# A change to a kernel

A Trainium2 kernel in raw Bass. Each change is traced through the code before it is run; then its result is given, and at the end why.

## The inputs

From the reference program:

~~~python
D_MODEL = 1024
BATCH = 1
SEQ = 256
DEPTH = 2
GRID_W = 64
N_MEM = 256
HEAD_DIM = 64
NORM_EPS = 1e-6
MEM_HEADS = 4
MEM_DIM = MEM_HEADS * HEAD_DIM
MIX_DIM = D_MODEL - MEM_DIM
NA_HEADS = MIX_DIM // HEAD_DIM
NA_WIN_H = 8
NA_WIN_W = 16
NA_QBLK_W = 16
NA_KBLK_W = NA_QBLK_W + NA_WIN_W
NA_IN = 3 * MIX_DIM + MEM_DIM
GLA_HEADS = 4
GLA_DK = MIX_DIM // 2 // GLA_HEADS
GLA_DV = MIX_DIM // GLA_HEADS
GLA_GATE_RANK = 16
GLA_TAU = 16.0
GLA_CHUNK = 64
GLA_IN = 2 * GLA_HEADS * GLA_DK + 2 * MIX_DIM + 2 * GLA_GATE_RANK + MEM_DIM
N_GROUPS = 4
EXPERTS_PER_GROUP = 8
N_EXPERTS = N_GROUPS * EXPERTS_PER_GROUP
TOP_K = 2
EXPERT_FF = 512
MOE_BLOCK = 256
N_NA_LAYERS = (DEPTH + 1) // 2
N_GLA_LAYERS = DEPTH // 2
kernel_name = "hybrid_na_gla_hmoe_encoder"
_drawn_inputs = setup_inputs
def setup_inputs(seed: int = 0) -> dict:
    key = jax.random.key(seed)
    ks = jax.random.split(key, 21)
    nrm = lambda k, shape, s: jax.random.normal(k, shape, jnp.float32) * s
    D = D_MODEL
    return {
        "x": nrm(ks[0], (BATCH, SEQ, D), 1.0),
        "mem": nrm(ks[1], (BATCH, N_MEM, D), 1.0),
        "mem_norm": 1.0 + nrm(ks[2], (D,), 0.02),
        "final_norm": 1.0 + nrm(ks[3], (D,), 0.02),
        "norm_mix": 1.0 + nrm(ks[4], (DEPTH, D), 0.02),
        "norm_ffn": 1.0 + nrm(ks[5], (DEPTH, D), 0.02),
        "w_mem_kv": nrm(ks[6], (DEPTH, D, 2 * MEM_DIM), D ** -0.5),
        "w_out": nrm(ks[7], (DEPTH, D, D), D ** -0.5),
        "na_w_in": nrm(ks[8], (N_NA_LAYERS, D, NA_IN), D ** -0.5),
        "na_rpb": nrm(ks[9], (N_NA_LAYERS, NA_HEADS, 2 * NA_WIN_H - 1, 2 * NA_WIN_W - 1), 0.1),
        "gla_w_in": nrm(ks[10], (N_GLA_LAYERS, D, GLA_IN), D ** -0.5),
        "gla_gate_up": nrm(ks[11], (N_GLA_LAYERS, 2, GLA_GATE_RANK, GLA_HEADS * GLA_DK), GLA_GATE_RANK ** -0.5),
        "gla_gate_bias": nrm(ks[12], (N_GLA_LAYERS, 2, GLA_HEADS * GLA_DK), 0.1),
        "gla_out_norm": 1.0 + nrm(ks[13], (N_GLA_LAYERS, GLA_DV), 0.02),
        "moe_w_group": nrm(ks[14], (DEPTH, D, N_GROUPS), D ** -0.5),
        "moe_b_group": nrm(ks[15], (DEPTH, N_GROUPS), 0.01),
        "moe_w_router": nrm(ks[16], (DEPTH, D, N_EXPERTS), D ** -0.5),
        "moe_b_router": nrm(ks[17], (DEPTH, N_EXPERTS), 0.01),
        "moe_w1": nrm(ks[18], (DEPTH, N_EXPERTS, D, EXPERT_FF), D ** -0.5),
        "moe_w3": nrm(ks[19], (DEPTH, N_EXPERTS, D, EXPERT_FF), D ** -0.5),
        "moe_w2": nrm(ks[20], (DEPTH, N_EXPERTS, EXPERT_FF, D), EXPERT_FF ** -0.5),
    }
def setup_inputs(seed=0):
    import zlib
    import numpy as np
    out = dict(_drawn_inputs(seed))
    spreads = {}
    factors = {'mem_norm': 8.0,
     'final_norm': 27.043,
     'moe_b_group': 29.672,
     'na_rpb': 4.206,
     'gla_gate_up': 4.6,
     'gla_gate_bias': 8.0,
     'gla_out_norm': 31.44,
     'moe_b_router': 8.0,
     'norm_ffn': 2.672}
    for name, (base, spread) in spreads.items():
        noise = np.random.default_rng([zlib.crc32(name.encode()), seed]).standard_normal(out[name].shape)
        drawn = base * np.exp(spread * noise) if base else spread * noise
        out[name] = __import__('jax').numpy.asarray(drawn.astype(out[name].dtype))
    for name, factor in factors.items():
        out[name] = (out[name] * factor).astype(out[name].dtype)
    return out
~~~

## The kernel

This version passes the check below. Parts that the changes do not touch are left out, as marked.

~~~python
from contextlib import ExitStack
import concourse.bass as bass
from concourse import mybir
F32 = mybir.dt.float32
I32 = mybir.dt.int32
ALU = mybir.AluOpType
ACT = mybir.ActivationFunctionType
AX_X = mybir.AxisListType.X
P = 128
D = 1024
T = 256
TT = T // P
# ... lines 13 to 15 left out
DH = 64
MIX = 768
NPAIR = 6
MPAIR = 2
# ... lines 20 to 24 left out
NE = NG * EG
FF = 512
E4 = 4
CAP = 32
NQ = NE // E4
SELS = 2 * NQ + 2
FILLS = 12
SLOT = 4096
SLOTS = 10
XSLOTS = 8
PAIRS = NQ // 2
KV_AT = 3
ORDER = ((1, 2, 3, 4, 5, 7, 8, 0, 6, 9), (3, 9, 0, 1, 2, 7, 8, 4, 6, 5))
# ... lines 38 to 66 left out
def build(nc, x, mem, mem_norm, final_norm, norm_mix, norm_ffn, w_mem_kv, w_out, na_w_in, na_rpb, gla_w_in,
          gla_gate_up, gla_gate_bias, gla_out_norm, moe_w_group, moe_b_group, moe_w_router, moe_b_router,
          moe_w1, moe_w3, moe_w2, consts, out):
    with ExitStack() as ctx:
        def sb(name, shape, dt=F32):
            return ctx.enter_context(nc.sbuf_tensor(name, shape, dt))
        def sem(name):
            return ctx.enter_context(nc.semaphore(name))
# ... lines 75 to 82 left out
        xres = sb("xres", [P, TT, D])
        xs = sb("xs", [P, TT, D])
        kTm1 = sb("kTm1", [P, MPAIR, T])
        vm1 = sb("vm1", [P, TT, MPAIR * P])
        st = sb("st", [P, 96])
        scrap = sb("scrap", [P, 2])
# ... lines 89 to 91 left out
        eps = sb("eps", [P, 1])
# ... lines 93 to 105 left out
        ps = ctx.enter_context(nc.psum_tensor("ps", [P, 8, 512], F32))
# ... lines 107 to 143 left out
        ppos = cut(work, 0, TT, NE + E4)
# ... lines 145 to 147 left out
        selwT = cut(work, 672, TT, P)
# ... lines 149 to 152 left out
        yb = cut(work, 3488, D)
# ... lines 154 to 167 left out
        pposx = cut(work, 4600, TT, NE + E4)
        mem_tokens = cut(ring, 9 * SLOT + 2048, TT, D)
        fin = cut(ring, 5 * SLOT, TT, D)
        fnorm = cut(tail, 0, D)
        sqj = cut(ring, 5 * SLOT, 2 * D)
        def norm_src(i):
            return mem_tokens if i == 0 else xres
# ... lines 175 to 180 left out
        s_fn = sem("final_norm_in")
        s_out = sem("out_written")
        ring_in = [sem(f"ring_in{i}") for i in range(SLOTS)]
# ... lines 184 to 190 stand in the diff
        n_xs = sem("scaled")
        n_tr = sem("transposed")
        n_hT = sem("normed")
# ... lines 194 to 224 left out
        rt_mm = [sem(f"logits{i}") for i in range(2)]
        rt_d = [sem(f"exp_in{i}") for i in range(2)]
        rt_e = [sem(f"exp_out{i}") for i in range(2)]
# ... lines 228 to 237 stand in the diff
                self.selT_mm = sem(f"selT_mm_{tag}")
                self.picked = sem(f"picked_{tag}")
                self.picked_sb = sem(f"picked_rows_{tag}")
                self.gathered = sem(f"gathered_{tag}")
                self.xsel_ready = sem(f"xsel_ready_{tag}")
                self.selwT_ready = sem(f"selwT_ready_{tag}")
# ... lines 244 to 248 left out
                self.down_half = sem(f"down_first_half_{tag}")
                self.yb_ready = sem(f"yb_ready_{tag}")
                self.scattered = sem(f"scattered_{tag}")
                self.added = sem(f"added_{tag}")
        PRE0 = 10
        B1 = PRE0 + NQ * FILLS + 1
        PRE1 = B1 + 10
        def rows(w, c0, c1):
# ... lines 257 to 262 stand in the diff
        win0, win1 = na_w_in[0], gla_w_in[0]
        kv_slot = ORDER[0][KV_AT * FILLS % SLOTS]
        kvw = [region(0, 0, 512, KC), region(kv_slot, 0, 512, KC)]
# ... lines 266 to 269 left out
        wow = [[region(0, 0, D, 4), region(6, 0, D, 4)], [region(6, 0, D, 4), region(4, 0, D, 4)]]
# ... lines 271 to 277 left out
        landed_kv0 = (ring_in[0], 16)
        landed_v = (ring_in[1], 16)
        landed_qk = [(ring_in[3 + q], 32) for q in range(NPAIR // 2)]
        landed_wo0 = [(ring_in[0], 32), (ring_in[6], 16)]
        for slot, n in ((0, 2), (1, 1), (3, 2), (4, 2), (5, 2), (6, 1)):
            count[slot] += 16 * n
        def expert_fills(l, n_fills, pre):
            slots, there = [], []
            for n in range(n_fills):
                slot = ORDER[l][n % SLOTS]
# ... lines 288 to 296 left out
        for slot, n in ((6, 2), (3, 8), (9, 4), (0, 1), (4, 1)):
# ... lines 298 to 304 left out
        first, more = Quads("first"), Quads("more")
        class Main:
# ... lines 307 to 309 left out
            def fill(self, pair, n):
                return self.slots[n], self.there[n]
            def used(self, pair, n):
                return self.pre + n
        class Extra:
            def __init__(self):
                self.sig, self.ring_in, self.ring_used = more, more_in, more_used
            def fill(self, pair, n):
                slot = n % XSLOTS
                return slot, pair * (LAPS * 16) + (n // XSLOTS + 1) * 16
            def used(self, pair, n):
                return pair * (2 * FILLS) + (XSLOTS + n)
        more_in, more_used = [sem(f"more_in{i}") for i in range(XSLOTS)], sem("more_used")
        main = [Main(fills0, there0, PRE0), Main(fills1, there1, PRE1)]
        extra = Extra()
        def first_fill(l, g):
            return g * FILLS + (l == 0 and g >= KV_AT)
        w1v = [moe_w1[l].rearrange("e (p k) f -> p e (k f)", k=KC) for l in range(2)]
        w3v = [moe_w3[l].rearrange("e (p k) f -> p e (k f)", k=KC) for l in range(2)]
        w2v = [moe_w2[l].rearrange("e (p j) n -> p e (j n)", j=4) for l in range(2)]
# ... lines 330 to 348 left out
        def _(sp):
            sp.dma_start(mem_tokens, mem[0].rearrange("(a p) d -> p a d", p=P)).then_inc(s_mem, 16)
            sp.dma_start(xres[:], x[0].rearrange("(a p) d -> p a d", p=P)).then_inc(s_x, 16)
            def free(l, n):
                if n < SLOTS:
                    sp.wait_ge(*(free0, free1)[l][main[l].slots[n]])
                else:
                    sp.wait_ge(ring_used, main[l].used(0, n - SLOTS + 1))
            def load(rn, slot, l, g, f, sliced):
                w, i = f // 4, f % 4
                whole = (w1v, w3v, w2v)[w][l]
                if w in sliced:
                    dst = slot_view(slot).rearrange("p (e n) -> p e n", e=E4)
                    src = whole[:, bass.ds(g * E4, E4), i * 1024:i * 1024 + 1024]
                else:
                    dst = slot_view(slot).unsqueeze(1)
                    src = whole[:, bass.ds(g * E4 + i, 1), :]
                sp.dma_start(dst, src).then_inc(rn.ring_in[slot], 16)
            def further(l, n0):
                sp.wait_ge(rt_n[l], 1)
                lo, hi = rounds(sp, l)
                with sp.If(hi > lo):
                    sp.wait_ge(ring_used, main[l].used(0, n0))
                    with sp.Fori(lo, hi) as r:
                        with sp.Fori(0, PAIRS) as pair:
                            for s in range(2):
                                for f in range(FILLS):
                                    n = s * FILLS + f
# ... lines 377 to 383 stand in the diff
                    n0 = first_fill(l, g)
                    if g == NQ - 1:
                        further(l, n0)
                    if l == 0 and g == KV_AT:
                        free(0, n0 - 1)
# ... lines 389 to 400 stand in the diff
            sp.dma_start(kvw[0][:, :, 0:256], rows(w_mem_kv[0], 0, 256)).then_inc(ring_in[0], 16)
            sp.dma_start(kvw[0][:, :, 256:512], rows(w_mem_kv[0], 256, 512)).then_inc(s_memv, 16)
            sp.dma_start(vmqw0, rows(win0, 2 * MIX, 3 * MIX + 256)).then_inc(ring_in[1], 16)
            for q in range(NPAIR // 2):
                for t in range(2):
                    c0 = t * MIX + q * 2 * P
                    sp.dma_start(qkw2[q][t], rows(win0, c0, c0 + 2 * P)).then_inc(ring_in[3 + q], 16)
                if q == 0:
                    for r in range(2):
                        for i in range(NA_DR):
                            src = bass.AP(tensor=na_rpb.tensor,
                                          offset=na_rpb.offset + (i + 5 - r) * RPB_W + 15 - (GRID - 1),
                                          ap=[[1, GRID], [RPB_H * RPB_W, 2 * NPAIR], [1, GRID]])
                            sp.dma_start(rpbt[64 * r:64 * r + 64, :, i, :], src).then_inc(s_rpb, 16)
            sp.dma_start(wow[0][1], wo_src[0][1]).then_inc(ring_in[6], 16)
            sp.wait_ge(s_gup0, 1)
            for dst, src in small_loads():
                sp.dma_start(dst, src).then_inc(s_small, 16)
# ... lines 419 to 421 left out
            sp.wait_ge(ring_used, 1)
            sp.dma_start(wow[0][0], wo_src[0][0]).then_inc(ring_in[0], 16)
            experts(0)
            def last_use(slot):
                n = max(i for i in range(len(fills0)) if fills0[i] == slot)
                return PRE0 + n + 1
            sp.wait_ge(ring_used, last_use(6))
            sp.dma_start(rw1, rows(win1, 3 * MIX, 3 * MIX + 288)).then_inc(ring_in[6], 16)
            sp.wait_ge(ring_used, max(last_use(3), last_use(9)))
            for t in range(2):
                for j in range(3):
                    slot = 3 if 3 * t + j < 4 else 9
                    for c0, w0, n in ((0, j * DK, DK), (DK, 3 * DK + 32 * j, 32)):
                        sp.dma_start(qkw1[t][j][:, :, c0:c0 + n],
                                     rows(win1, t * HG * DK + w0, t * HG * DK + w0 + n)).then_inc(ring_in[slot], 16)
            sp.wait_ge(ring_used, max(last_use(0), last_use(1), last_use(2)))
            sp.dma_start(vgw1, rows(win1, MIX, 3 * MIX)).then_inc(ring_in[0], 16)
            sp.wait_ge(ring_used, last_use(4))
            sp.dma_start(wow[1][1], wo_src[1][1]).then_inc(ring_in[4], 16)
# ... lines 441 to 447 stand in the diff
        def _(pool):
            nc.gpsimd.memset(gup[:], 0.0).then_inc(s_gup0, 1)
            pool.wait_ge(s_cst, 16)
# ... lines 451 to 454 left out
            pool.wait_ge(first.added, NQ * 4)
# ... lines 456 to 461 left out
        def _(pe):
            def arrived(a):
                pe.wait_ge(*a)
            def keep_warm(n, bank):
                for _ in range(n):
                    pe.matmul(ps[:, bank, :], ident, cst[:, 0:512], start=True, stop=True)
# ... lines 468 to 475 left out
            def mem_kv(l):
# ... lines 477 to 479 left out
                else:
                    slot, there = main[0].fill(0, KV_AT * FILLS)
                    pe.wait_ge(ring_in[slot], there)
# ... lines 483 to 493 left out
                t.then_inc(ring_used, 1)
# ... lines 495 to 535 left out
            def route(l):
                rb = RTB[l]
                keep_warm(1, rb + 1)
                logits(l, 1).then_inc(rt_mm[l], 1)
                keep_warm(7, rb + 1)
                pe.wait_ge(rt_m[l], 1)
                pe.matmul(ps[:, rb + 1, 0:NE], tri, msk[:, 0, :], start=True, stop=True)
                pe.matmul(ps[:, rb + 1, NE:2 * NE], ones, msk[:, 0, :], start=True, stop=False)
# ... lines 544 to 549 stand in the diff
                    for a in range(TT):
                        t = pe.matmul(ps[:, half, :], sel[:, a].rearrange("p e s -> p (e s)"),
                                      xs[:, a, half * 512:half * 512 + 512], start=a == 0, stop=a == TT - 1)
                    t.then_inc(rn.sig.picked, 1)
                pe.wait_ge(rn.sig.sel_ready, sel_count + 1)
                for a in range(TT):
                    t = pe.transpose(ps[:, 2, a * P:(a + 1) * P], selw[:, a].rearrange("p e s -> p (e s)"), ident)
                t.then_inc(rn.sig.selT_mm, 1)
                pe.wait_ge(rn.sig.picked_sb, c * 2 + 2)
                for k in range(KC):
                    t = pe.transpose(ps[:, k // 4, (k % 4) * P:(k % 4) * P + P], xrow[:, k::KC], ident)
                t.then_inc(rn.sig.gathered, 1)
                def landed(f):
                    slot, there = rn.fill(pair, n0 + f)
                    pe.wait_ge(rn.ring_in[slot], there)
                    return slot_view(slot)
# ... lines 566 to 568 left out
                def down(j, half, e, w):
                    return pe.matmul(ps[32 * e:32 * e + 32, 6 + half, :], actT[:, j, 32 * e:32 * e + 32], w,
                                     start=j == 0, stop=j == 3, tile_position=(0, 32 * e))
                for m in range(2):
                    if m in sliced:
                        for f in range(4):
                            if m == 0 and f % 2 == 0:
                                pe.wait_ge(rn.sig.xsel_ready, c * 2 + f // 2 + 1)
                            w = landed(4 * m + f)
                            for kk in range(2):
                                for e in range(E4):
                                    o = e * 1024 + kk * FF
                                    t = up(m, 2 * f + kk, e, w[:, o:o + FF])
                            t.then_inc(rn.ring_used, 1)
                        continue
                    ws = [landed(4 * m + e) for e in range(E4)]
                    for k in range(KC):
                        if m == 0 and k % 4 == 0:
                            pe.wait_ge(rn.sig.xsel_ready, c * 2 + k // 4 + 1)
                        for e in range(E4):
                            t = up(m, k, e, ws[e][:, k * FF:k * FF + FF])
                            if k == KC - 1:
                                t.then_inc(rn.ring_used, 1)
                pe.wait_ge(rn.sig.act_ready, c + 1)
                for j in range(4):
                    t = pe.transpose(ps[:, 3, j * P:(j + 1) * P], act[:, j::4], ident)
# ... lines 595 to 634 stand in the diff
                with pe.If(hi > lo):
                    with pe.Fori(lo, hi) as r:
                        with pe.Fori(0, PAIRS) as pair:
# ... lines 638 to 644 stand in the diff
                        mem_kv(1)
                        pe.wait_ge(kv_cp[1], 2)
                    if g == NQ - 1:
                        further(l)
                    quad(main[l], l, l * NQ + g, 0, first_fill(l, g), l * SELS + 2 * g + 1, SLICED[g])
                if l == 0:
                    keep_warm(2, 2)
# ... lines 652 to 656 left out
            keep_warm(2, 7)
            transposes(0, mem_tokens)
            transposes(1, xs)
# ... lines 660 to 671 left out
            for m in range(MPAIR):
# ... lines 673 to 676 left out
                t.then_inc((v_mm[0], ring_used)[m], m + 1)
# ... lines 678 to 682 left out
            for p in range(NPAIR):
# ... lines 684 to 692 left out
                t.then_inc(qk_mm if p % 2 == 0 else ring_used, 1)
# ... lines 694 to 713 left out
            out_proj(0, 0, (5,), 5).then_inc(ring_used, 2)
# ... lines 715 to 719 left out
            out_proj(0, 1, (5,), 5).then_inc(ring_used, 2)
# ... lines 721 to 737 left out
            t.then_inc(ring_used, 1)
# ... lines 739 to 754 left out
            t.then_inc(ring_used, 2)
# ... lines 756 to 830 left out
            for a in range(TT):
# ... lines 832 to 843 left out
                else:
                    t.then_inc(ring_used, 5)
# ... lines 846 to 862 left out
            transpose_tile(4, xres, 0, NBANK[4][0])
            out_proj(1, 1, (3, 4), 5)
            logits(1, 0)
            out_proj(1, 1, (5,), 5).then_inc(ring_used, 2)
            keep_warm(1, RTB[1] + 1)
            pe.wait_ge(res[1], 2)
            transpose_tile(4, xres, 1, NBANK[4][1])
# ... lines 870 to 872 left out
        def _(act_e):
# ... lines 874 to 876 left out
            def table(func):
                nc.scalar.activation(scrap[:, 1:2], scrap[:, 0:1], func).then_inc(s_scrap, 1)
            def norm(i):
                src = norm_src(i)
# ... lines 881 to 888 stand in the diff
                    nc.scalar.activation(st[:, 24 + 2 * i + a:25 + 2 * i + a], st[:, 2 * i + a:2 * i + a + 1], ACT.Sqrt,
                                         bias=eps[:, 0:1], scale=1.0 / D).then_inc(n_sd, 1)
            def copy_kv(l):
                act_e.wait_ge(kv_mm[l], 1)
                nc.scalar.copy(kTm[l].rearrange("p m t -> p (m t)"), ps[:, KVB[l], :]).then_inc(kv_cp[l], 1)
                act_e.wait_ge(ring_used, (1, main[0].used(0, KV_AT * FILLS + 1))[l])
                nc.scalar.copy(vm[l].rearrange("p a n -> p (a n)"), ps[:, KVB[l] + 1, :]).then_inc(kv_cp[l], 1)
            def exps(l, n, prob, raw):
                act_e.wait_ge(at_mx, n + 1)
                for h in range(2):
                    for a in range(TT):
                        i = 2 * h + a
                        src = ps[:, 2 + h, a * T:(a + 1) * T] if raw else prob[:, h, a, :]
                        nc.scalar.activation(prob[:, h, a, :], src, ACT.Exp, bias=st[:, 40 + i:41 + i],
                                             scale=DH ** -0.5 if raw else 1.0,
                                             accum_out=st[:, 44 + i:45 + i]).then_inc(at_ex, 1)
# ... lines 905 to 915 left out
                    nc.scalar.copy(mixTs[l][:, c, :], ps[:, 6, 0:T]).then_inc(at_oT, 1)
            def route(l):
                act_e.wait_ge(rt_d[l], 1)
# ... lines 919 to 925 stand in the diff
                act_e.wait_ge(rn.sig.selT_mm, c + 1)
                nc.scalar.copy(selwT.rearrange("p a t -> p (a t)"), ps[:, 2, 0:T]).then_inc(rn.sig.selwT_ready, 1)
                act_e.wait_ge(rn.ring_used, rn.used(pair, n0 + 4))
                nc.scalar.activation(sg, ps[:, 4, :], ACT.Sigmoid).then_inc(rn.sig.sig_done, 1)
# ... lines 930 to 940 stand in the diff
                with act_e.If(hi > lo):
# ... lines 942 to 956 stand in the diff
            act_e.wait_ge(s_mem, 16)
            norm(0)
            act_e.wait_ge(s_x, 16)
            norm(1)
# ... lines 961 to 963 left out
            for m in range(MPAIR):
# ... lines 965 to 967 left out
                else:
                    act_e.wait_ge(ring_used, 3)
# ... lines 970 to 973 left out
            for p in range(NPAIR):
# ... lines 975 to 977 left out
                else:
                    act_e.wait_ge(ring_used, 3 + (p + 1) // 2)
# ... lines 980 to 986 left out
            copy_o(0, N1 - 1, NPAIR - 1)
            table(ACT.Sqrt)
# ... lines 989 to 996 stand in the diff
            nc.scalar.copy(mqT1.rearrange("p m t -> p (m t)"), ps[:, 5, :]).then_inc(mq_cp[1], 1)
            act_e.wait_ge(l_na, 1)
            nc.scalar.activation(ki, ki, ACT.Exp).then_inc(l_ex, 1)
            act_e.wait_ge(l_ex, 1)
            nc.scalar.activation(ki, ki, ACT.Ln, bias=1.0).then_inc(l_ln, 1)
            def copy_qk(j):
                if j < 2:
                    act_e.wait_ge(gq_mm, j + 1)
                else:
                    act_e.wait_ge(ring_used, B1 + 3)
                for dst, src in ((slice(0, DK), slice(0, DK)), (slice(32 * j, 32 * j + 32), slice(DK, P))):
                    h = j if dst.start == 0 and dst.stop == DK else HG - 1
                    nc.scalar.mul(qT[dst, h, :], ps[src, 4 + j, 0:T], DK ** -0.5).then_inc(gq_cp, 1)
                    nc.scalar.copy(kT[dst, h, :], ps[src, 4 + j, T:2 * T]).then_inc(gq_cp, 1)
# ... lines 1011 to 1013 left out
            nc.scalar.activation(qs, bcum, ACT.Exp, scale=1 / 16).then_inc(e_done, 1)
            act_e.wait_ge(d_mid, 2)
            nc.scalar.activation(ki, qi, ACT.Exp, scale=-1 / 16).then_inc(e_done, 1)
            act_e.wait_ge(e_done, 2)
            nc.scalar.activation(qi, qi, ACT.Exp, scale=1 / 16).then_inc(e_done, 1)
            act_e.wait_ge(d_last, 2)
            nc.scalar.activation(ks, ks, ACT.Exp, scale=1 / 16).then_inc(e_done, 1)
# ... lines 1021 to 1046 left out
            table(ACT.Sqrt)
            for a in range(TT):
                if a == 0:
                    act_e.wait_ge(o_mm, 1)
                else:
                    act_e.wait_ge(ring_used, B1 + 8)
                for h in range(HG):
                    i = HG * a + h
                    nc.scalar.activation(sqj[:, i * DV:(i + 1) * DV], ps[:, OB[a] + h // 2, (h % 2) * DV:(h % 2 + 1) * DV],
                                         ACT.Square, accum_out=st[:, 64 + i:65 + i]).then_inc(o_sq, 1)
                act_e.wait_ge(o_var, a + 1)
                nc.scalar.activation(st[:, 80 + HG * a:84 + HG * a], st[:, 72 + HG * a:76 + HG * a], ACT.Sqrt).then_inc(o_sd, 1)
# ... lines 1059 to 1061 left out
                    nc.scalar.copy(mixT1[:, 4 * b:4 * b + n, a * P:(a + 1) * P],
                                   ps[:, (6, 0)[a] + b, 0:n * P].rearrange("p (c t) -> p c t", t=P)).then_inc(m_cp, 1)
            norm(4)
# ... lines 1065 to 1073 stand in the diff
        def _(dve):
            V = nc.vector
            cnt = [0]
            def link(ins):
                cnt[0] += 1
                ins.then_inc(dchain, 1)
                dve.wait_ge(dchain, cnt[0])
            def norm_scale(i):
                dve.wait_ge(n_sd, TT * (i + 1))
                link(V.reciprocal(st[:, 48 + 2 * i:50 + 2 * i], st[:, 24 + 2 * i:26 + 2 * i]))
                return st[:, 48 + 2 * i:50 + 2 * i]
            def tile_scale(i, a):
                dve.wait_ge(n_sd, TT * i + a + 1)
                r = st[:, 48 + 2 * i + a:49 + 2 * i + a]
                link(V.reciprocal(r, st[:, 24 + 2 * i + a:25 + 2 * i + a]))
                return r
            def columns(i, a, hdst):
                dve.wait_ge(n_tr, TT * i + a + 1)
                b = NBANK[i][a]
                V.tensor_tensor(hdst[:, :, a * P:(a + 1) * P],
                                ps[:, b:b + 2, :].rearrange("p b (k t) -> p (b k) t", t=P),
                                gcol[:, i, :].unsqueeze(2).to_broadcast([P, KC, P]), ALU.mult).then_inc(n_hT, 1)
            def scale_tokens(i, dst):
                for a in range(TT):
                    V.tensor_scalar(dst[:, a, :], norm_src(i)[:, a, :], tile_scale(i, a), None, ALU.mult).then_inc(n_xs, 1)
            def softmax_max(l, n, prob, raw):
                dve.wait_ge(at_sc, n + 1)
                if raw:
                    link(V.tensor_reduce(st[:, 36:40].rearrange("p (h a) -> p h a", h=2),
                                         ps[:, 2:4, :].rearrange("p h (a k) -> p h a k", a=TT), AX_X, ALU.max))
                    V.tensor_scalar(st[:, 40:44], st[:, 36:40], -DH ** -0.5, None, ALU.mult).then_inc(at_mx, 1)
                    return
                for h in range(2):
                    for a in range(TT):
                        bias = rpbt[:, 2 * (n - MPAIR) + h, 2 - 2 * a:6 - 2 * a, :].rearrange("p r c -> p (r c)")
# ... lines 1109 to 1111 left out
                V.tensor_scalar(st[:, 40:44], st[:, 36:40], -1.0, None, ALU.mult).then_inc(at_mx, 1)
            def softmax_div(l, n, prob):
                dve.wait_ge(at_ex, 4 * (n + 1))
                link(V.reciprocal(st[:, 60:64], st[:, 44:48]))
                V.tensor_tensor(prob.rearrange("p h a k -> p (h a) k"), prob.rearrange("p h a k -> p (h a) k"),
                                st[:, 60:64].unsqueeze(2).to_broadcast([P, 4, T]), ALU.mult).then_inc(at_p, 1)
            def add_mixed(l):
                i = 2 * l + 2
                for a in range(TT):
                    if a == 0 and l == 0:
                        dve.wait_ge(ring_used, PRE0 - 2)
                    elif a == 0:
                        dve.wait_ge(wo_mm, 1)
                    else:
                        dve.wait_ge(ring_used, (PRE0, PRE1)[l])
# ... lines 1127 to 1133 left out
            def one_hot(dst, vals, top, n, tmp):
                im = iotam[:, 0:n].unsqueeze(1).to_broadcast([P, TT, n])
                for a in range(TT):
                    ins = V.scalar_tensor_tensor(tmp[:, a, :], vals[:, a, :], top[:, a:a + 1], iotam[:, 0:n],
# ... lines 1138 to 1170 left out
            def gates(l):
# ... lines 1172 to 1176 left out
                link(V.tensor_tensor(sc[:, 10, :], sc[:, 9, :], sc[:, 6, :], ALU.mult))
                link(V.memset(wtok, 0.0))
                link(V.tensor_tensor(t32a, oh1, sc[:, 9, :].unsqueeze(2).to_broadcast([P, TT, NE]), ALU.mult))
                link(V.tensor_tensor(t32b, oh2, sc[:, 10, :].unsqueeze(2).to_broadcast([P, TT, NE]), ALU.mult))
                link(V.tensor_tensor(wtok[:, :, 0:NE], t32a, t32b, ALU.add))
            def further_rounds(l):
                link(V.tensor_tensor(cmp8, ntmp[:, 0:1].to_broadcast([P, 8]), cst[:, C_THR:C_THR + 8], ALU.is_gt))
                link(V.tensor_reduce(ntmp[:, 1:2], cmp8, AX_X, ALU.add))
                if l == 0:
                    link(V.tensor_copy(roundf[:], ntmp[:, 1:2]))
# ... lines 1187 to 1189 left out
            def select(pos, done, g):
                V.tensor_tensor(sel, iota.unsqueeze(1).unsqueeze(1).to_broadcast([P, TT, E4, CAP]),
                                pos[:, :, bass.ds(g * E4, E4)].unsqueeze(3).to_broadcast([P, TT, E4, CAP]),
                                ALU.is_equal).then_inc(done, 1)
            def select_w(done, g, count):
# ... lines 1195 to 1201 stand in the diff
                                    gcol[:, 2 + 2 * l, 4 * b:4 * b + 4].unsqueeze(2).to_broadcast([P, 4, P]),
                                    ALU.mult).then_inc(rn.sig.xsel_ready, 1)
                dve.wait_ge(rn.sig.sel_ready, sel_count)
                select(pos, rn.sig.sel_ready, g + 1)
                dve.wait_ge(rn.sig.selT_mm, c + 1)
                select_w(rn.sig.sel_ready, g + 1, sel_count + 1)
                dve.wait_ge(rn.sig.sig_done, c + 1)
                V.tensor_tensor(sg, sg, ps[:, 4, :], ALU.mult).then_inc(rn.sig.silu, 1)
                dve.wait_ge(rn.sig.silu, c + 1)
                dve.wait_ge(rn.ring_used, rn.used(pair, n0 + 8))
                V.tensor_tensor(act, sg, ps[:, 5, :], ALU.mult).then_inc(rn.sig.act_ready, 1)
                for half in range(2):
                    for a in range(TT):
# ... lines 1215 to 1227 stand in the diff
                        select(pposx, more.sel_ready, 0)
                        select_w(more.sel_ready, 0, r * SELS + 1)
                        with dve.Fori(0, PAIRS) as pair:
                            for s in range(2):
# ... lines 1232 to 1239 stand in the diff
                link(V.tensor_reduce(ntmp[:, 0:1], ps[:, RTB[l] + 2, 0:NE], AX_X, ALU.max))
                gates(l)
                select_w(first.sel_ready, 0, l * SELS + 1)
                further_rounds(l)
# ... lines 1244 to 1250 stand in the diff
            dve.wait_ge(s_cst, 16)
            scale_tokens(0, mem_tokens)
            dve.wait_ge(s_x, 16)
            scale_tokens(1, xs)
# ... lines 1255 to 1277 left out
            V.scalar_tensor_tensor(ki, qs, -1.0, qs, ALU.mult, ALU.min).then_inc(l_na, 1)
# ... lines 1279 to 1281 left out
            V.tensor_tensor_scan(bcum[:, 0], ks[:, 0], qi[:, 0], 0.0, ALU.mult, ALU.add).then_inc(d_b, 1)
            V.tensor_tensor_scan(bcum[:, 1][:, ::-1], ks[:, 1][:, ::-1], qi[:, 1][:, ::-1], 0.0, ALU.mult, ALU.add).then_inc(d_b, 1)
# ... lines 1284 to 1296 left out
            for i, (e, by, s) in enumerate(((qs, qT, None), (ki, kT, k_in), (qi, qT, q_in), (ks, kT, k_st))):
# ... lines 1298 to 1302 left out
                for d in range(2):
                    V.tensor_tensor(e[:, d], e[:, d], by.rearrange("p h t -> p (h t)"), ALU.mult).then_inc(s, 1)
# ... lines 1305 to 1315 left out
            def new_state(i):
# ... lines 1317 to 1324 left out
                for h in range(HG):
                    ins = V.scalar_tensor_tensor(state[:, d, step, h, :], state[:, d, step - 1, h, :],
# ... lines 1327 to 1329 left out
            def gate(a):
                dve.wait_ge(g_ex, a + 1)
                link(V.tensor_tensor(g1[:, a, :], g1[:, a, :], sig1[:, a, :], ALU.mult))
                link(V.tensor_tensor(g1[:, a, :].rearrange("p (h v) -> p h v", v=DV),
                                     g1[:, a, :].rearrange("p (h v) -> p h v", v=DV),
                                     gnorm[:].unsqueeze(1).to_broadcast([P, HG, DV]), ALU.mult))
# ... lines 1336 to 1341 left out
            for a in range(TT):
                dve.wait_ge(o_sq, HG * (a + 1))
                V.tensor_scalar(st[:, 72 + HG * a:76 + HG * a], st[:, 64 + HG * a:68 + HG * a], 1.0 / DV, EPS,
                                ALU.mult, ALU.add).then_inc(o_var, 1)
                dve.wait_ge(o_sd, a + 1)
                link(V.reciprocal(st[:, 88 + HG * a:92 + HG * a], st[:, 80 + HG * a:84 + HG * a]))
                o = ps[:, OB[a]:OB[a] + 2, 0:2 * DV].rearrange("p b (h v) -> p b h v", h=2)
                r = st[:, 88 + HG * a:88 + HG * a + HG].rearrange("p (b h) -> p b h", h=2)
                link(V.tensor_tensor(sig1[:, a].rearrange("p (b h v) -> p b h v", b=2, h=2), o,
                                     r.unsqueeze(3).to_broadcast([P, 2, 2, DV]), ALU.mult))
                V.tensor_tensor(g1[:, a, :], g1[:, a, :], sig1[:, a, :], ALU.mult).then_inc(o_mix, 1)
# ... lines 1353 to 1361 stand in the diff
    from concourse.bass_utils import run_bass_kernel_spmd as run
    nc = bacc.Bacc("TRN2", target_bir_lowering=False, num_devices=1, dynamic_dma_scratch_size=1024)
    arrays, args = {}, []
# ... lines 1365 to 1370 left out
    o = nc.dram_tensor("out_0", (1, T, D), F32, kind="ExternalOutput").ap()
# ... lines 1372 to 1377 left out
~~~

## The check

Each version is built for the chip and then run in the instruction-level simulator with its race detector on. The run must end, and the outputs must be finite and agree with the reference within bounds. A version can fail by a data race, a semaphore race, a deadlock, NaN or inf, wrong values, a read of memory that it has not written, or a refusal by the build. The simulator fills memory that was never written with NaN and refuses most reads of bytes that still belong to an earlier tile.

## Change 1, to the kernel above

~~~diff
--- before.py
+++ after.py
@@ -184,7 +184,8 @@
         ring_used = sem("ring_used")
         dchain = sem("dve_chain")
         sp_spare = sem("sp_spare")
-        fin_ready = sem("final_ready")
+        fin_ready, fin_first = sem("final_scale_and_second_half"), sem("final_first_half")
+        h_sq = sem("first_half_squares_and_variance")
         next_round = sem("next_round")
         n_sq = sem("squares")
         n_sd = sem("deviation")
@@ -228,10 +229,8 @@
         rt_m = [sem(f"routed{i}") for i in range(2)]
         rt_p = [sem(f"positions{i}") for i in range(2)]
         rt_n = [sem(f"rounds{i}") for i in range(2)]
-        pos_saved = [sem(f"positions_saved{i}") for i in range(2)]
-        again = [sem(f"last_group_selected_again{i}") for i in range(2)]
-        half_in = [sem(f"last_slice_first_half_in{i}") for i in range(2)]
-        extra_done = [sem(f"further_rounds_done{i}") for i in range(2)]
+        again = [sem(f"positions_kept_and_last_group_selected_again{i}") for i in range(2)]
+        half_in = [sem(f"third_slice_half{i % 2}_in{i // 2}") for i in range(4)]
         class Quads:
             def __init__(self, tag):
                 self.sel_ready = sem(f"sel_ready_{tag}")
@@ -257,6 +256,8 @@
             return w.rearrange("(p k) n -> p k n", k=KC)[:, :, c0:c1]
         def slot_view(slot):
             return ring[:, slot * SLOT:(slot + 1) * SLOT]
+        def half_columns(slot):
+            return slot_view(slot).rearrange("p (j e n) -> p j e n", j=2, e=E4)
         def region(slot, off, n, k):
             a = ring[:, slot * SLOT + off:slot * SLOT + off + n * k]
             return a.rearrange("p (k n) -> p k n", k=k)
@@ -377,7 +378,7 @@
                                     slot, _ = extra.fill(0, n)
                                     sp.wait_ge(more_used, extra.used(r * PAIRS + pair, n - XSLOTS + 1))
                                     load(extra, slot, l, pair * 2 + s, f, ())
-                    sp.wait_ge(extra_done[l], 1)
+                    sp.wait_ge(again[l], 3)
                     sp.sem_inc(sp_spare, 1)
             def experts(l):
                 for g in range(NQ):
@@ -389,12 +390,13 @@
                         sp.dma_start(kvw[1], rows(w_mem_kv[1], 0, 512)).then_inc(ring_in[kv_slot], 16)
                     for f in range(FILLS):
                         free(l, n0 + f)
-                        if g == NQ - 1 and f == FILLS - 1:
-                            slot = main[l].slots[n0 + f]
-                            dst = slot_view(slot).rearrange("p (e n) -> p e n", e=E4)
-                            src = w2v[l][:, bass.ds(g * E4, E4), 3 * D:4 * D]
-                            sp.dma_start(dst[:, :, 0:512], src[:, :, 0:512]).then_inc(half_in[l], 16)
-                            sp.dma_start(dst[:, :, 512:D], src[:, :, 512:D]).then_inc(ring_in[slot], 16)
+                        if g == NQ - 1 and f >= FILLS - 2:
+                            slot, half = main[l].slots[n0 + f], f - (FILLS - 2)
+                            dst = half_columns(slot)
+                            src = w2v[l][:, g * E4:g * E4 + E4, 2 * D:4 * D].rearrange(
+                                "p e (j n) -> p j e n", j=2)[:, :, :, half * 512:half * 512 + 512]
+                            for j in range(2):
+                                sp.dma_start(dst[:, j], src[:, j]).then_inc((half_in[2 * l + half], ring_in[slot])[j], 16)
                             continue
                         load(main[l], main[l].slots[n0 + f], l, g, f, SLICED[g])
             sp.sem_inc(more_used, XSLOTS)
@@ -441,7 +443,8 @@
             sp.wait_ge(ring_used, B1 + 1)
             sp.dma_start(wow[1][0], wo_src[1][0]).then_inc(ring_in[6], 16)
             experts(1)
-            sp.wait_ge(fin_ready, 1)
+            sp.wait_ge(fin_first, 1)
+            sp.wait_ge(fin_ready, 2)
             sp.dma_start(out[0, 0:P, :], fin[:, 0, :]).then_inc(s_out, 16)
             sp.wait_ge(s_out, 32)
         @block.gpsimd
@@ -544,6 +547,10 @@
                 pe.matmul(ps[:, rb + 1, NE:2 * NE], tri, msk[:, 1, :], start=False, stop=True).then_inc(rt_p[l], 1)
                 pe.matmul(ps[:, rb + 2, 0:NE], ones, msk[:, 0, :], start=True, stop=False)
                 pe.matmul(ps[:, rb + 2, 0:NE], ones, msk[:, 1, :], start=False, stop=True).then_inc(rt_p[l], 1)
+            def scatter(rn, half):
+                for a in range(TT):
+                    pe.matmul(ps[:, 4 + 2 * a + half, :], selwT[:, a, :], yb[:, half * 512:half * 512 + 512],
+                              start=True, stop=True).then_inc(rn.sig.scattered, 1)
             def quad(rn, l, c, pair, n0, sel_count, sliced=()):
                 pe.wait_ge(rn.sig.sel_ready, sel_count)
                 for half in range(2):
@@ -595,40 +602,43 @@
                 t.then_inc(rn.sig.actT_mm, 1)
                 pe.wait_ge(rn.sig.actT_ready, c + 1)
                 if 2 in sliced:
-                    for j in range(4):
-                        if j < 3:
-                            w = landed(8 + j)
-                        else:
-                            keep_warm(2, 2)
-                            w = slot_view(rn.fill(pair, n0 + 8 + j)[0])
+                    for j in range(2):
+                        w = landed(8 + j)
                         for half in range(2):
-                            if j == 3 and half == 0:
-                                pe.wait_ge(half_in[l], 16)
-                            elif j == 3:
-                                landed(8 + j)
                             for e in range(E4):
                                 o = e * D + half * 512
                                 t = down(j, half, e, w[:, o:o + 512])
-                            if (j, half) == (3, 0):
-                                t.then_inc(rn.sig.down_half, 1)
                         t.then_inc(rn.ring_used, 1)
-                else:
-                    ws = [landed(8 + e) for e in range(E4)]
                     for half in range(2):
-                        for j in range(4):
+                        slot, there = rn.fill(pair, n0 + 10 + half)
+                        w = half_columns(slot)
+                        for j in range(2):
+                            if j == 0:
+                                pe.wait_ge(half_in[2 * l + half], 16)
+                            else:
+                                pe.wait_ge(rn.ring_in[slot], there)
                             for e in range(E4):
-                                o = j * D + half * 512
-                                t = down(j, half, e, ws[e][:, o:o + 512])
-                                if (j, half) == (3, 1):
-                                    t.then_inc(rn.ring_used, 1)
+                                t = down(2 + j, half, e, w[:, j, e, :])
+                        t.then_inc(rn.ring_used, 1)
                         if half == 0:
-                            t.then_inc(rn.sig.down_half, 1)
+                            pe.wait_ge(rn.sig.selwT_ready, c + 1)
+                        pe.wait_ge(rn.sig.yb_ready, c * 2 + half + 1)
+                        scatter(rn, half)
+                    return
+                ws = [landed(8 + e) for e in range(E4)]
+                for half in range(2):
+                    for j in range(4):
+                        for e in range(E4):
+                            o = j * D + half * 512
+                            t = down(j, half, e, ws[e][:, o:o + 512])
+                            if (j, half) == (3, 1):
+                                t.then_inc(rn.ring_used, 1)
+                    if half == 0:
+                        t.then_inc(rn.sig.down_half, 1)
                 pe.wait_ge(rn.sig.selwT_ready, c + 1)
                 for half in range(2):
                     pe.wait_ge(rn.sig.yb_ready, c * 2 + half + 1)
-                    for a in range(TT):
-                        pe.matmul(ps[:, 4 + 2 * a + half, :], selwT[:, a, :], yb[:, half * 512:half * 512 + 512],
-                                  start=True, stop=True).then_inc(rn.sig.scattered, 1)
+                    scatter(rn, half)
             def further(l):
                 pe.wait_ge(rt_n[l], 1)
                 lo, hi = rounds(pe, l)
@@ -638,7 +648,7 @@
                             for s in range(2):
                                 quad(extra, l, r * NQ + pair * 2 + s, r * PAIRS + pair, s * FILLS,
                                      r * SELS + pair * 4 + (2 * s + 1))
-                    pe.wait_ge(again[l], 2)
+                    pe.wait_ge(again[l], 3)
             def experts(l):
                 for g in range(NQ):
                     if l == 0 and g == KV_AT:
@@ -881,8 +891,6 @@
                 for a in range(TT):
                     if i in (2, 4):
                         act_e.wait_ge(res[i // 2 - 1], a + 1)
-                    if i in (3, 5):
-                        act_e.wait_ge(first.added, ((i - 3) // 2 * NQ + NQ - 1) * 4 + 3 + a)
                     nc.scalar.activation(xs[:, a, :], src[:, a, :], ACT.Square,
                                          accum_out=st[:, 2 * i + a:2 * i + a + 1]).then_inc(n_sq, 1)
                     act_e.wait_ge(n_sq, TT * i + a + 1)
@@ -919,7 +927,17 @@
                 nc.scalar.activation(t4a, t4a, ACT.Exp).then_inc(rt_e[l], 1)
                 act_e.wait_ge(rt_d[l], 2)
                 nc.scalar.activation(sc[:, 6, :], sc[:, 5, :], ACT.Exp).then_inc(rt_e[l], 1)
-            def quad(rn, c, pair, n0):
+            def first_halves(l):
+                i = 3 + 2 * l
+                for a in range(TT):
+                    act_e.wait_ge(first.added, (l * NQ + NQ - 1) * 4 + 1 + a)
+                    nc.scalar.activation(xs[:, a, 0:512], xres[:, a, 0:512], ACT.Square,
+                                         accum_out=st[:, 12 + 2 * i + a:13 + 2 * i + a]).then_inc(h_sq, 1)
+                for a in range(TT):
+                    act_e.wait_ge(h_sq, 4 * l + a + 1)
+                    nc.scalar.activation(st[:, 76 + 2 * i + a:77 + 2 * i + a], st[:, 12 + 2 * i + a:13 + 2 * i + a],
+                                         ACT.Identity, bias=eps[:, 0:1], scale=1.0 / D).then_inc(h_sq, 1)
+            def quad(rn, c, pair, n0, halves, last_of=None):
                 for half in range(2):
                     act_e.wait_ge(rn.sig.picked, c * 2 + half + 1)
                     nc.scalar.copy(xrow[:, half * 512:half * 512 + 512], ps[:, half, :]).then_inc(rn.sig.picked_sb, 1)
@@ -930,11 +948,14 @@
                 act_e.wait_ge(rn.sig.actT_mm, c + 1)
                 nc.scalar.copy(actT.rearrange("p j s -> p (j s)"), ps[:, 3, :]).then_inc(rn.sig.actT_ready, 1)
                 for half in range(2):
-                    if half == 0:
-                        act_e.wait_ge(rn.sig.down_half, c + 1)
+                    if half == 0 and last_of is None:
+                        act_e.wait_ge(rn.sig.down_half, halves)
                     else:
-                        act_e.wait_ge(rn.ring_used, rn.used(pair, n0 + 12))
+                        act_e.wait_ge(rn.ring_used, rn.used(pair, n0 + 11 + half))
                     nc.scalar.copy(yb[:, half * 512:half * 512 + 512], ps[:, 6 + half, :]).then_inc(rn.sig.yb_ready, 1)
+                    if half == 0 and last_of is not None:
+                        table(ACT.Sqrt)
+                        first_halves(last_of)
             def further(l):
                 act_e.wait_ge(rt_n[l], 1)
                 lo, hi = rounds(act_e, l)
@@ -942,15 +963,26 @@
                     with act_e.Fori(lo, hi) as r:
                         with act_e.Fori(0, PAIRS) as pair:
                             for s in range(2):
-                                quad(extra, r * NQ + pair * 2 + s, r * PAIRS + pair, s * FILLS)
-                    act_e.wait_ge(extra_done[l], 1)
+                                quad(extra, r * NQ + pair * 2 + s, r * PAIRS + pair, s * FILLS, r * NQ + pair * 2 + (s + 1))
+                    act_e.wait_ge(again[l], 3)
             def experts(l):
                 for g in range(NQ):
                     if l == 0 and g == KV_AT:
                         copy_kv(1)
                     if g == NQ - 1:
                         further(l)
-                    quad(main[l], l * NQ + g, 0, first_fill(l, g))
+                    quad(main[l], l * NQ + g, 0, first_fill(l, g), l * (NQ - 1) + g + 1,
+                         l if g == NQ - 1 else None)
+            def second_halves(l):
+                i = 3 + 2 * l
+                for a in range(TT):
+                    act_e.wait_ge(first.added, (l * NQ + NQ - 1) * 4 + 3 + a)
+                    nc.scalar.activation(xs[:, a, 512:D], xres[:, a, 512:D], ACT.Square,
+                                         accum_out=st[:, 2 * i + a:2 * i + a + 1]).then_inc(n_sq, 1)
+                    act_e.wait_ge(n_sq, TT * i + a + 1)
+                    act_e.wait_ge(h_sq, 4 * l + 3 + a)
+                    nc.scalar.activation(st[:, 24 + 2 * i + a:25 + 2 * i + a], st[:, 2 * i + a:2 * i + a + 1], ACT.Sqrt,
+                                         bias=st[:, 76 + 2 * i + a:77 + 2 * i + a], scale=1.0 / D).then_inc(n_sd, 1)
             act_e.wait_ge(s_scrap, 1)
             table(ACT.Sqrt)
             act_e.wait_ge(s_eps, 1)
@@ -989,8 +1021,7 @@
             norm(2)
             route(0)
             experts(0)
-            table(ACT.Sqrt)
-            norm(3)
+            second_halves(0)
             act_e.wait_ge(r_mm, 1)
             nc.scalar.copy(rT, ps[:, 4, 0:T]).then_inc(r_cp, 1)
             act_e.wait_ge(ring_used, B1 + 1)
@@ -1065,9 +1096,12 @@
             route(1)
             act_e.dma_start(fnorm, final_norm.rearrange("(o d) -> o d", o=1).to_broadcast([P, D])).then_inc(s_fn, 16)
             experts(1)
-            table(ACT.Sqrt)
-            norm(5)
-            act_e.wait_ge(fin_ready, 2)
+            second_halves(1)
+            for a in range(TT):
+                act_e.wait_ge(fin_ready, 2 * a + 1)
+                nc.scalar.mul(fin[:, a, 0:512], fin[:, a, 0:512], st[:, 58 + a:59 + a]).then_inc(fin_first, 1)
+            act_e.wait_ge(fin_first, 2)
+            act_e.wait_ge(fin_ready, 4)
             act_e.dma_start(out[0, P:T, :], fin[:, 1, :]).then_inc(s_out, 16)
             act_e.wait_ge(s_out, 32)
         @block.vector
@@ -1195,7 +1229,7 @@
                 dve.wait_ge(done, count)
                 V.tensor_tensor(selw, sel, wtok[:, :, bass.ds(g * E4, E4)].unsqueeze(3).to_broadcast([P, TT, E4, CAP]),
                                 ALU.mult).then_inc(done, 1)
-            def quad(rn, l, c, pair, n0, g, sel_count, pos):
+            def quad(rn, l, c, pair, n0, g, sel_count, pos, weigh=False):
                 dve.wait_ge(rn.sig.gathered, c + 1)
                 for b in range(2):
                     V.tensor_tensor(xsel[:, 4 * b:4 * b + 4, :], ps[:, b, :].rearrange("p (k t) -> p k t", t=P),
@@ -1215,13 +1249,18 @@
                         cols = xres[:, a, half * 512:half * 512 + 512]
                         dve.wait_ge(rn.sig.scattered, c * 4 + (2 * half + a + 1))
                         V.tensor_tensor(cols, cols, ps[:, 4 + 2 * a + half, :], ALU.add).then_inc(rn.sig.added, 1)
+                    if weigh and half == 0:
+                        dve.wait_ge(s_fn, 16)
+                        for a in range(TT):
+                            dve.wait_ge(rn.sig.added, c * 4 + a + 1)
+                            link(V.tensor_tensor(fin[:, a, 0:512], xres[:, a, 0:512], fnorm[:, 0:512], ALU.mult))
                 dve.wait_ge(rn.sig.added, c * 4 + 4)
             def further(l):
                 dve.wait_ge(rt_n[l], 1)
                 lo, hi = rounds(dve, l)
                 with dve.If(hi > lo):
-                    V.tensor_copy(pposx, ppos).then_inc(pos_saved[l], 1)
-                    dve.wait_ge(pos_saved[l], 1)
+                    V.tensor_copy(pposx, ppos).then_inc(again[l], 1)
+                    dve.wait_ge(again[l], 1)
                     with dve.Fori(lo, hi) as r:
                         V.tensor_scalar(pposx, pposx, -float(CAP), None, ALU.add).then_inc(next_round, 1)
                         dve.wait_ge(next_round, r + 1)
@@ -1232,8 +1271,7 @@
                                 quad(extra, l, r * NQ + pair * 2 + s, r * PAIRS + pair, s * FILLS, pair * 2 + s,
                                      r * SELS + pair * 4 + (2 + 2 * s), pposx)
                     select(ppos, again[l], NQ - 1)
-                    select_w(again[l], NQ - 1, 1)
-                    V.memset(scrap[:, 0:1], 1.0).then_inc(extra_done[l], 1)
+                    select_w(again[l], NQ - 1, 2)
             def experts(l):
                 select(ppos, first.sel_ready, 0)
                 dve.wait_ge(rt_p[l], 2)
@@ -1244,7 +1282,7 @@
                 for g in range(NQ):
                     if g == NQ - 1:
                         further(l)
-                    quad(main[l], l, l * NQ + g, 0, first_fill(l, g), g, l * SELS + 2 + 2 * g, ppos)
+                    quad(main[l], l, l * NQ + g, 0, first_fill(l, g), g, l * SELS + 2 + 2 * g, ppos, l == 1 and g == NQ - 1)
             V.memset(scrap[:], 1.0).then_inc(s_scrap, 1)
             V.memset(eps[:], EPS).then_inc(s_eps, 1)
             dve.wait_ge(s_mem, 16)
@@ -1353,9 +1391,13 @@
             add_mixed(1)
             route(1)
             experts(1)
-            dve.wait_ge(s_fn, 16)
             for a in range(TT):
-                V.scalar_tensor_tensor(fin[:, a, :], xres[:, a, :], tile_scale(5, a), fnorm, ALU.mult, ALU.mult).then_inc(fin_ready, 1)
+                dve.wait_ge(n_sd, TT * 5 + a + 1)
+                r = st[:, 58 + a:59 + a]
+                V.reciprocal(r, st[:, 34 + a:35 + a]).then_inc(fin_ready, 1)
+                dve.wait_ge(fin_ready, 2 * a + 1)
+                V.scalar_tensor_tensor(fin[:, a, 512:D], xres[:, a, 512:D], r, fnorm[:, 512:D],
+                                       ALU.mult, ALU.mult).then_inc(fin_ready, 1)
 def kernel(**inputs):
     import numpy as np
     import concourse.bacc as bacc
~~~

### Trace

1. Hunks in order:
 - Semaphores: `fin_first` and `h_sq` added; `pos_saved` and `extra_done` removed (2 each); `half_in` grows from 2 to 4; `again[l]` gets one more increment.
 - `half_columns(slot)` views a slot as [P, 2, 4, 512].
 - SP `further`: waits `again[l] >= 3`.
 - SP `experts`: the last two fills of the last quad become column halves of w2 slices 2 and 3.
 - SP end: waits `fin_first` and `fin_ready`.
 - PE: `scatter` helper; the sliced down path is rewritten and ends in `return`; `again` wait 3.
 - ACT: `norm` loses its 3/5 case; `first_halves`, `second_halves`; `quad` waits changed; last multiply of `fin` on ACT.
 - DVE: `weigh` writes the first half of `fin`; `again` counting; final loop does the second half.

2. Semaphore total. Added: 2 for `fin_first`/`h_sq` and 2 in `half_in`. Removed: 4. Net growth is 0, and the names stay distinct through `i % 2` and `i // 2`.

3. `again[l]`. DVE increments at the copy of `ppos` (1), waits 1, increments at `select` (2), and `select_w(again[l], NQ - 1, 2)` waits 2 and increments to 3. PE, ACT and SP wait 3, which only the last of these can complete. The old `extra_done` stood after the same instructions, so no order is lost with the memset. Outside the `If`, nobody waits on it.

4. DMA of the last fills. NQ = 8, so g = 7. For f = 10, half = 0; f = 11, half = 1. The source is columns 2D:4D viewed as [P, 2, 4, 1024], cut to 512 columns; `src[:, j]` is [P, 4, 512], equal to `dst[:, j]`. Column block 2D + j·D is slice 2 + j, and PE calls `down(2 + j, half, e, w[:, j, e, :])`, which reads `actT[:, 2 + j]`. The j = 0 copy raises `half_in[2*l + half]` by 16, the j = 1 copy raises `ring_in[slot]` by 16, so each slot still gets 16 per fill and `there` holds. PE waits for each before its reads. Both copies are behind `free(l, n0 + f)`.

5. Does any other quad enter the sliced w2 path and wait for a half that does not come yet? The old code waited for `half_in[l]` there too, loaded only at g = 7. An earlier quad with 2 in `SLICED[g]` would have hung, so only g = 7 has it. That also fixes `down_half`: 7 increments per layer on `first`. ACT's `halves` is l·7 + g + 1: 1..7 in layer 0, 8..14 in layer 1, exactly the PE count. Further rounds never take the sliced path, and wait r·8 + pair·2 + s + 1, the old c + 1.

6. ACT's half waits in the last quad. Layer 0: n0 = 85, `PRE0` = 10; half 0 waits 10 + 96 = 106, half 1 waits 107 = `B1`. PE releases f = 8, 9 after both halves of j = 0, 1, then f = 10 after half 0 of j = 2, 3, making 106. Bank 6 is complete then (start at j = 0, stop at j = 3). Layer 1 has n0 = 84 and the same shape.

7. PSUM banks. After half 0, PE waits `selwT_ready` and `yb_ready` c·2 + 1, then scatters to banks 4 and 6. Bank 4 (gate) was read by ACT and DVE before `act_ready`, which PE waited for. Bank 6 was read by the ACT copy that raised `yb_ready`. Half 1 accumulates in bank 7, whose j = 0, 1 partials stay untouched by the scatter to 4 and 6; an accumulation bit is cleared per bank and quadrant, as the Trainium skill's PSUM page says, so bank 7 keeps its bits. Half 1 then scatters to 5 and 7, after ACT has copied 7. DVE reads 4 and 6 each after its own scatter, and PE's half 1 writes only 5 and 7.

8. Is there a cycle? ACT after half 0 waits `first.added` at 4c + 1 and 4c + 2. DVE makes these from scatters 4c + 1, 4c + 2, which need only yb half 0. ACT then copies half 1 and PE scatters 4c + 3, 4c + 4. DVE's `weigh` waits `s_fn`, whose DMA ACT issued before `experts(1)`. Nothing closes a circle.

9. `first_halves` writes junk to xs. PE's last read of xs is this quad's pick, and ACT waited `picked` c·2 + 2 earlier. Its xres reads are columns 0:512, while DVE's later adds are columns 512:D. `h_sq`: squares give 4l + 1, 4l + 2, variances 4l + 3, 4l + 4. Waits 4l + 1 and 4l + 2 precede the variance reads, and `second_halves` waits 4l + 3 + a. All increments are from ACT, whose queue is strict FIFO per the Trainium skill's PSUM page, so they come in order.

10. Columns of st. i = 3 uses 18, 19 and 82, 83; i = 5 uses 22, 23 and 86, 87; all are below 96. The GLA part uses 80..87 for deviations between the two layers' tails. Columns 82, 83 are last read on ACT at `second_halves(0)`, before ACT writes them anew. The DVE reads of 86, 87 precede `o_mix` in layer 1, and ACT later follows DVE through `res` and `added`. No printed line uses 12..23. Value: sqrt(s2/D + (s1/D + eps)) equals the old deviation. `n_sq` still counts 7, 8 and 11, 12.

11. `fin` covers half of slot 5, and `weigh` writes it before the quad ends. Layer 1's order places slot 5 at n % 10 = 9, so its last fill is n = 89, f = 5. Fills 90..95 use 3, 9, 0, 1, 2, 7. DVE waited `used(pair, n0 + 8)` before `act`, covering f = 5. The space is free. The `link` calls are outside any loop, and complete before the next DVE instruction.

12. Ending. DVE: reciprocal makes `fin_ready` 1, second half 2, then 3 and 4. ACT multiplies `fin[:, a, 0:512]` by st 58 + a after 1 and 3; those columns equal 48 + 10 + a, and the source 34 + a equals 24 + 10 + a. The first half was xres·fnorm, so the product agrees with the old one. SP needs `fin_first` 1 and `fin_ready` 2 for tile 0; ACT waits 2 and 4 for tile 1. The multiply takes a [P, 1] scale, which the Trainium skill's ScalarE page allows as a pointer operand.

13. Next phase: removing the waits of `norm(3)` is covered by `second_halves`, at 4c + 3 + a. DVE rescales xs tile a only after `n_sd`, which follows ACT's writes of that tile. The removed `keep_warm(2, 2)` guarded nothing.

14. Forecast: no fault follows from the printed lines. The riskiest access is the early write of `fin` over slot 5, closed by `dve.wait_ge(rn.ring_used, rn.used(pair, n0 + 8))`. What remains is use of st 18..23 in lines left out. The version should pass.

Verdict before the run: it passes the check (chance of passing: 87 in 100).

### Result

The version passed the check. It also gave the right result on a Trainium2 chip.

## Why change 1 passed

A near version deadlocked:

~~~text
DeadlockException: Deadlock detected!
simulate(): machine quiescent with 56 timeline(s) still parked — deadlock:
  core 0 I-3516: parked on SemWait { wait: SyncWait { sync_type: semaphore, id: 224, ant_name: Some("yb_ready_first"), wait_mode: sem_ge_imm, wait_value: Some(17), wait_reg: None }, receive_overhead_ns: 29 }
  core 0 I-5354: parked on SemWait { wait: SyncWait { sync_type: semaphore, id: 223, ant_name: Some("down_first_half_first"), wait_mode: sem_ge_imm, wait_value: Some(9), wait_reg: None }, receive_overhead_ns: 8 }
[cut]
~~~

From that version to this one:

~~~diff
--- before.py
+++ after.py
@@ -938,5 +938,5 @@
                     nc.scalar.activation(st[:, 76 + 2 * i + a:77 + 2 * i + a], st[:, 12 + 2 * i + a:13 + 2 * i + a],
                                          ACT.Identity, bias=eps[:, 0:1], scale=1.0 / D).then_inc(h_sq, 1)
-            def quad(rn, c, pair, n0, last_of=None):
+            def quad(rn, c, pair, n0, halves, last_of=None):
                 for half in range(2):
                     act_e.wait_ge(rn.sig.picked, c * 2 + half + 1)
@@ -950,5 +950,5 @@
                 for half in range(2):
                     if half == 0 and last_of is None:
-                        act_e.wait_ge(rn.sig.down_half, c + 1)
+                        act_e.wait_ge(rn.sig.down_half, halves)
                     else:
                         act_e.wait_ge(rn.ring_used, rn.used(pair, n0 + 11 + half))
@@ -964,5 +964,5 @@
                         with act_e.Fori(0, PAIRS) as pair:
                             for s in range(2):
-                                quad(extra, r * NQ + pair * 2 + s, r * PAIRS + pair, s * FILLS)
+                                quad(extra, r * NQ + pair * 2 + s, r * PAIRS + pair, s * FILLS, r * NQ + pair * 2 + (s + 1))
                     act_e.wait_ge(again[l], 3)
             def experts(l):
@@ -972,5 +972,6 @@
                     if g == NQ - 1:
                         further(l)
-                    quad(main[l], l * NQ + g, 0, first_fill(l, g), l if g == NQ - 1 else None)
+                    quad(main[l], l * NQ + g, 0, first_fill(l, g), l * (NQ - 1) + g + 1,
+                         l if g == NQ - 1 else None)
             def second_halves(l):
                 i = 3 + 2 * l
~~~

The easiest place to break is the count of `rn.sig.down_half`. The sliced down path on PE now ends in `return` and no longer increments it, so the last quad of each layer adds nothing. With NQ = 8, layer 0 leaves `first.down_half` at 7, and the first quad of layer 1 (c = 8) raises it to 8.

The near version kept `act_e.wait_ge(rn.sig.down_half, c + 1)`, which there is 9. The message shows this value: I-5354 is parked on `down_first_half_first` at 9. I-3516 is parked on `yb_ready_first` at 17, which is `c * 2 + half + 1` for c = 8 and half = 0, so it is likely PE waiting for the copy that the first wait holds back. The message does not name the engines.

This version passes `l * (NQ - 1) + g + 1`. It asks for 1 to 7 in layer 0 and 8 to 14 in layer 1, exactly what PE produces. The last quad takes the other branch, `rn.used(pair, n0 + 11 + half)`: 106 and 107 in layer 0, which the releases after fills 10 and 11 reach.

The rule is from code: a wait must ask for no more than the increments that can precede it. The new early write of `fin` is also ordered: slot 5's last fill is n = 89, and DVE has already waited `rn.used(pair, n0 + 8)`.

The trace in hindsight. The forecast was right. Step 5 decided it: it counted 7 increments per layer and matched them to `halves`, the very place where the near version deadlocked. Steps 6 to 8 closed the 106 and 107 waits, the bank use and a possible cycle. 

Step 5 inferred from the old `half_in` wait which quads slice w2, since `SLICED` is left out. Step 10 left open whether omitted lines use st columns 18 to 23; the right values in the simulator and on the chip make a harmful overlap there unlikely. The pass also agrees with the early write of `fin` in step 11.

To carry over. When a change takes an increment away from one kind of iteration, recount every wait on that semaphore across the layer boundary, because a target computed from the plain iteration index (here `c + 1`) then asks for more than is ever produced.
